# A change to a kernel

A Trainium2 kernel in Tile for eight cores. Each change is traced through the code before it is run; then its result is given, and at the end why.

## The inputs

From the reference program:

~~~python
D_MODEL = 1024
BATCH = 1
SEQ = 256
DEPTH = 2
D_MIX = D_MODEL
D_MLSTM = D_MIX // 2
D_S5 = D_MIX - D_MLSTM
MLSTM_HEADS = 4
MLSTM_HEAD_DIM = D_MLSTM // MLSTM_HEADS
MLSTM_CHUNK = 64
CONV_WIDTH = 4
S5_GROUP = 16
S5_GROUPS = D_S5 // S5_GROUP
S5_STATE = 64
D_FF_DENSE = 2816
N_EXPERTS = 8
TOP_K = 2
D_FF_EXPERT = 3584
N_DENSE = (DEPTH + 1) // 2
N_MOE = DEPTH // 2
RMS_EPS = 1e-6
PROJ_SPLITS = (D_MLSTM, 2 * D_MLSTM, 3 * D_MLSTM, 4 * D_MLSTM,
               4 * D_MLSTM + MLSTM_HEADS, 4 * D_MLSTM + 2 * MLSTM_HEADS)
PROJ_COLS = 4 * D_MLSTM + 2 * MLSTM_HEADS + D_S5
kernel_name = "hybrid_mlstm_s5_moe_trunk"
~~~

The reference program's inputs, by name, type and shape, before any split over the cores:

~~~text
x: bfloat16 [1, 256, 1024]
norm_mix: bfloat16 [2, 1024]
w_in: bfloat16 [2, 1024, 2568]
conv_qk: bfloat16 [2, 4, 1024]
b_igate: bfloat16 [2, 4]
b_fgate: bfloat16 [2, 4]
norm_mlstm: bfloat16 [2, 512]
s5_a_re: bfloat16 [2, 32, 64]
s5_a_im: bfloat16 [2, 32, 64]
s5_log_dt: bfloat16 [2, 32]
s5_b_re: bfloat16 [2, 32, 64, 16]
s5_b_im: bfloat16 [2, 32, 64, 16]
s5_c_re: bfloat16 [2, 32, 16, 64]
s5_c_im: bfloat16 [2, 32, 16, 64]
s5_d: bfloat16 [2, 512]
w_glu: bfloat16 [2, 512, 512]
norm_s5: bfloat16 [2, 512]
w_out: bfloat16 [2, 1024, 1024]
norm_ffn: bfloat16 [2, 1024]
ffn_w_gate: bfloat16 [1, 1024, 2816]
ffn_w_up: bfloat16 [1, 1024, 2816]
ffn_w_down: bfloat16 [1, 2816, 1024]
moe_w_router: bfloat16 [1, 1024, 8]
moe_b_router: bfloat16 [1, 8]
moe_w_gate: bfloat16 [1, 8, 1024, 3584]
moe_w_up: bfloat16 [1, 8, 1024, 3584]
moe_w_down: bfloat16 [1, 8, 3584, 1024]
norm_final: bfloat16 [1024]
~~~

## The kernel

This version passes the check below. Parts that the changes do not touch are left out, as marked.

~~~python
import math
from contextlib import ExitStack
import concourse.bass as bass
from concourse import mybir
F32 = mybir.dt.float32
F16 = mybir.dt.float16
BF16 = mybir.dt.bfloat16
ALU = mybir.AluOpType
ACT = mybir.ActivationFunctionType
AX = mybir.AxisListType
ENG = mybir.EngineType
CORES = ("core_a", "core_b", "hbm")
GROUPS = [list(range(8))]
EPS = 1e-6
L = 4
NCH = 256 // L
NGU = 7
NDN = 5
LNEXP = "natural_log_exp_and_others"
SILU = "silu_and_others"
GELU = "gelu_apprx_tanh_and_others"
EXP = "exp_and_others"
SOFTPLUS = "softplus"
# ... lines 24 to 36 left out
def kernel(tc, ins, outs):
    nc = tc.nc
    V, S, G, T, SP = nc.vector, nc.scalar, nc.gpsimd, nc.tensor, nc.sync
# ... lines 40 to 43 left out
    with es:
        es.enter_context(tc.manual_schedule(engines={ENG.PE, ENG.Activation, ENG.DVE, ENG.SP, ENG.Pool}))
        const = es.enter_context(tc.sbuf_pool(name="const", bufs=1))
        gus = [const.tile([128, 8, 896], BF16, name=f"gus{i}") for i in range(NGU)]
        dns = [const.tile([128, 4, 1024], BF16, name=f"dns{i}") for i in range(NDN - 1)]
        wbig = const.tile([128, 4112], BF16, name="wbig")
# ... lines 50 to 55 left out
        def ps(shape, name, dt=F32):
            return pss.tile(shape, dt, name=name, tag="s")
        def ft(name, tag=None, shape=(128, 256), dt=F32):
            return act.tile(list(shape), dt, name=name, tag=tag or name)
        behind = [None]
        def load(eng, out, in_):
            d = eng.dma_start(out=out, in_=in_)
            if behind[0] is not None:
                tc.add_manual_dep(d.ins, behind[0], mybir.DependencyInfo(mybir.DependencyClass.Sync, mybir.DependencyReason.DATA),
                                  reason="bulk loads leave the DMA engines to the send")
        xin = act.tile([128, 2, 1024], BF16, name="xin", tag="T4")
        for a in range(2):
            SP.dma_start(out=xin[:, a], in_=ins["x"][0, 128 * a:128 * a + 128, :])
        ldt = const.tile([128, 2, 2], BF16, name="ldt")
# ... lines 70 to 73 left out
        vr = const.tile([8, 128], BF16, name="vr")
        vrc = const.tile([16, 128], BF16, name="vrc")
        S.dma_start(out=vr[:], in_=ins["norm_mix"][0].rearrange("(k p) -> k p", p=128))
        cq = ins["conv_qk"][:, :, :].rearrange("l j c -> (l j) c")
        S.dma_start(out=vrc[0:8, :], in_=cq[:, bass.ds(head * 128, 128)])
        S.dma_start(out=vrc[8:16, :], in_=cq[:, bass.ds(head * 128 + 512, 128)])
        vr2 = const.tile([13, 128], BF16, name="vr2")
        NC_ = 514
        wraw, wglu, wout_raw, wif = [], [], [], []
        def load_mix(l, small=True):
            w = wbig[:].rearrange("p (k c) -> p k c", c=NC_)
            wi = ins["w_in"][l].rearrange("(k p) c -> p k c", p=128)
            def part(dst, n, off):
                load(SP, w[:, :, dst:dst + n], wi[:, :, bass.ds(off, n)])
            f8 = wp.tile([128, 8, 8], BF16, name=f"wif{l}", tag="wif")
# ... lines 89 to 97 left out
        def pick_gates(l):
            w, f8 = wraw[l], wif[l]
            for a in range(2):
                V.tensor_copy(w[:, :, 512 + a:513 + a], f8[:, :, bass.ds(head + 4 * a, 1)])
        def load_glu(l):
            g = wp.tile([128, 4, 512], BF16, name=f"wglu{l}", tag="wglu")
            load(SP, g[:], ins["w_glu"][l].rearrange("(k p) c -> p k c", p=128))
            wglu.append(g)
        def load_out(l):
            o = wp.tile([128, 8, 128], BF16, name=f"woutr{l}", tag="woutr")
            load(SP, o[:], ins["w_out"][l].rearrange("(k p) c -> p k c", p=128))
            wout_raw.append(o)
        load_mix(0)
        own = bass.ds(pid * 128, 128)
        SP.dma_start(out=vr2[0:2, 0:64], in_=ins["norm_mlstm"][:, :])
        SP.dma_start(out=vr2[0:2, 64:128], in_=ins["s5_d"][:, :])
        SP.dma_start(out=vr2[2:4, :], in_=ins["norm_ffn"][:, own])
        SP.dma_start(out=vr2[4:5, :], in_=ins["norm_mix"][1:2, own])
        SP.dma_start(out=vr2[5:13, :], in_=ins["norm_s5"][:, :].rearrange("l (k p) -> (l k) p", p=128))
        load_glu(0)
        load_out(0)
        xown = act.tile([128, 2, 128], BF16, name="xown")
        SP.dma_start(out=xown[:], in_=ins["x"][0][:, bass.ds(pid * 128, 128)].rearrange("(a p) d -> p a d", p=128))
        Q = G
        a_raw = const.tile([128, 2, 2, 2], BF16, name="a_raw")
        b_raw = const.tile([128, 2, 2, 2, 16], BF16, name="b_raw")
        c_raw = const.tile([64, 2, 2, 64], BF16, name="c_raw")
        def load_b(l, eng):
            for ci, kb in enumerate(("s5_b_re", "s5_b_im")):
                eng.dma_start(out=b_raw[:, ci, l], in_=ins[kb][l].rearrange("(j g) p h -> (g p) j h", g=2))
        id32 = const.tile([128, 128], F32, name="id32")
        G.memset(id32[:], 1.0)
        G.affine_select(out=id32[:], in_=id32[:], compare_op=ALU.is_equal, fill=0.0, base=0, pattern=[[-1, 128]], channel_multiplier=1)
        for ci, ka in enumerate(("s5_a_re", "s5_a_im")):
            Q.dma_start(out=a_raw[:, ci], in_=ins[ka][:, :, :].rearrange("l (j g) p -> (g p) l j", g=2))
        mi = const.tile([128, L + NCH], F32, name="mi")
# ... lines 134 to 136 left out
        for ci, kc in enumerate(("s5_c_re", "s5_c_im")):
            Q.dma_start(out=c_raw[:, ci], in_=ins[kc][:, :, :, :].rearrange("l g h p -> (g h) l p"))
        bg = const.tile([128, 2, 2], BF16, name="bg")
        S.dma_start(out=bg[:, 0], in_=ins["b_igate"][:, bass.ds(head, 1)].rearrange("l o -> (l o)").partition_broadcast(128))
        S.dma_start(out=bg[:, 1], in_=ins["b_fgate"][:, bass.ds(head, 1)].rearrange("l o -> (l o)").partition_broadcast(128))
# ... lines 142 to 145 left out
        if True:
            load(SP, fd[:, 0:2], ins["ffn_w_down"][0][0:256].rearrange("(k p) c -> p k c", p=128))
            load(SP, fd[0:96, 2], ins["ffn_w_down"][0][256:352])
        brt = const.tile([128, 8], BF16, name="brt")
        wr_raw = const.tile([128, 8, 8], BF16, name="wr_raw")
        nfin = const.tile([128, 128], BF16, name="nfin")
        if True:
            load_b(1, SP)
            load(SP, wr_raw[:], ins["moe_w_router"][0].rearrange("(k p) e -> p k e", p=128))
            load(SP, brt[:], ins["moe_b_router"][0].partition_broadcast(128))
            load(SP, nfin[:], ins["norm_final"][bass.ds(pid * 128, 128)].partition_broadcast(128))
        def load_gate(e):
            load(SP, gus[(e + 1) % NGU][:, :, 0:448], ins["moe_w_gate"][0, e].rearrange("(k p) c -> p k c", p=128))
        def load_up(e):
            wg = gus[(e + 1) % NGU]
            wu = ins["moe_w_up"][0, e].rearrange("(k p) c -> p k c", p=128)
            load(SP, wg[:, :, 512:896], wu[:, :, 0:384])
            load(SP, wg[:, :, 448:512], wu[:, :, 384:448])
        def load_gu(e):
            load_gate(e)
            load_up(e)
        def load_dn(e):
            wd = dns[(e + 1) % NDN]
            if e < NDN:
                G.memset(wd[64:128, 3], 0.0)
            load(SP, wd[:, 0:3], ins["moe_w_down"][0, e, 0:384].rearrange("(k p) c -> p k c", p=128))
            load(SP, wd[0:64, 3], ins["moe_w_down"][0, e, 384:448])
        idb = const.tile([128, 128], BF16, name="idb")
        V.tensor_copy(idb[:], id32[:])
        id16 = const.tile([128, 128], F16, name="id16")
        V.tensor_copy(id16[:], id32[:])
        oneb = const.tile([128, 128], BF16, name="oneb")
        V.memset(oneb[:], 1.0)
        one16 = const.tile([128, 128], F16, name="one16")
        V.memset(one16[:], 1.0)
        one32 = const.tile([128, 64], F32, name="one32")
        V.memset(one32[:], 1.0)
        z16 = const.tile([128, 512], F16, name="z16")
        V.memset(z16[:], 0.0)
        mhalf = const.tile([128, 1], F32, name="mhalf")
        V.memset(mhalf[:], -0.5)
        epst = const.tile([128, 3], F32, name="epst")
# ... lines 188 to 190 left out
        tri = const.tile([128, 128], F32, name="tri")
        G.memset(tri[:], 0.0)
        G.affine_select(out=tri[:], in_=tri[:], compare_op=ALU.is_ge, fill=1e30, base=0, pattern=[[1, 128]], channel_multiplier=-1)
        mC = const.tile([64, 4], F32, name="mC")
        G.memset(mC[:], 1.0)
        G.affine_select(out=mC[:], in_=mC[:], compare_op=ALU.is_ge, fill=0.0, base=0, pattern=[[-16, 4]], channel_multiplier=1)
        G.affine_select(out=mC[:], in_=mC[:], compare_op=ALU.is_ge, fill=0.0, base=15, pattern=[[16, 4]], channel_multiplier=-1)
        mem = gus[NGU - 1][:].rearrange("p k c -> p (k c)").bitcast(F16)
        abd, LC = mem[:, 0:2208], mem[:, 2208:4416]
        ct = wp.tile([128, 2, 2, 128], F16, name="ct")
# ... lines 201 to 203 left out
        trib = const.tile([128, 128], BF16, name="trib")
        G.memset(trib[:], 1.0)
        G.affine_select(out=trib[:], in_=trib[:], compare_op=ALU.is_gt, fill=0.0, base=0, pattern=[[1, 128]], channel_multiplier=-1)
        iosl = const.tile([128, 512], F16, name="iosl")
        G.iota(iosl[:], pattern=[[1, 512]], base=0, channel_multiplier=0, allow_small_or_imprecise_dtypes=True)
        io8 = const.tile([128, 8], F32, name="io8")
        G.iota(io8[:], pattern=[[1, 8]], base=0, channel_multiplier=0, allow_small_or_imprecise_dtypes=True)
        wt_ = [pswm.tile([128, 512], F32, name="pwarm")]
        def warm(n):
            for _ in range(n):
                T.matmul(wt_[0][:], lhsT=z16[:, 0:128], rhs=z16[:], start=True, stop=True)
        ssq0 = const.tile([128, 2], F32, name="ssq0")
        xsq0 = act.tile([128, 1024], BF16, name="xsq0", tag="T3")
# ... lines 217 to 225 left out
        vT = const.tile([128, 24], F32, name="vT")
        vT2 = const.tile([128, 13], F32, name="vT2")
# ... lines 228 to 231 left out
        def late_vectors():
            pv2 = ps([128, 13], "pv2", BF16)
            T.transpose(pv2[:], vr2[:], idb[0:13, 0:13])
            V.tensor_copy(vT2[:], pv2[:])
        warm(7)
        hx0 = act.tile([128, 8, 256], F16, name="hx0", tag="T2")
        def hx0_op(k):
            if k < 6:
                V.tensor_scalar(hx0[:, k], ptx[k // 4][:, k % 4], vT[:, k:k + 1], None, ALU.mult)
            else:
                S.activation(hx0[:, k], ptx[1][:, k - 4], ACT.Copy, scale=vT[:, k:k + 1])
        def rstd(ssq, r=None, raw=False):
            if r is None:
                r = act.tile([128, 2], F32, name="rtok", tag="rtok")
            if raw:
                G.tensor_scalar(r[:], ssq, 1.0 / 1024, EPS, ALU.mult, ALU.add)
                ssq = r[:]
            G.tensor_tensor(r[:], ssq, mhalf[:, 0:1].to_broadcast([128, 2]), ALU.pow)
            return r
        def rbcast(r):
            prb = ps([128, 256], "prb")
            for a in range(2):
                T.matmul(prb[:, 128 * a:128 * a + 128], lhsT=r[:, a:a + 1].to_broadcast([128, 128]), rhs=id32[:], start=True, stop=True)
            rb = ft("rb")
            S.activation(rb[:], prb[:], ACT.Copy)
            return rb
        NM = L + NCH
        MAGIC = 12582912.0
        sc = const.tile([128, 4, 2, NM], F32, name="sc")
        sc16 = const.tile([128, 4, 2, NCH], F16, name="sc16")
        mag = const.tile([128, 4, L], F32, name="mag")
        pw = const.tile([128, 4, 2, L], F32, name="pw")
        pw16 = const.tile([128, 4, 2, L], F16, name="pw16")
        fk = const.tile([128, 4, 2, L], F32, name="fk")
        a32 = const.tile([128, 2, 2, 2], F32, name="a32")
        adt = const.tile([128, 2, 2, 2], F32, name="adt")
        dt = const.tile([128, 2, 2], F32, name="dt")
        ph = const.tile([128, 4], F32, name="ph")
        pr = const.tile([128, 4], F32, name="pr")
        taus = [None, None]
        def s5_phase(l, between):
            q = slice(2 * l, 2 * l + 2)
            tau = wp.tile([128, 2, 2, NM], F32, name=f"tau{l}", tag="tau")
            tr = wp.tile([128, 2, 2, NM], F32, name=f"tr{l}", tag="D")
            V.tensor_tensor(tau[:, :, 0], mi[:, None, :].to_broadcast([128, 2, NM]), ph[:, q, None].to_broadcast([128, 2, NM]), ALU.mult)
            between()
            V.tensor_scalar(tau[:, :, 1], tau[:, :, 0], 0.25, None, ALU.add)
            between()
            V.tensor_scalar(tr[:], tau[:], MAGIC, MAGIC, ALU.add, ALU.subtract)
            between()
            V.tensor_tensor(tau[:], tau[:], tr[:], ALU.subtract)
            taus[l] = tau
        def s5_sin(l):
            S.activation(sc[:, 2 * l:2 * l + 2], taus[l][:], ACT.Sin, scale=6.283185)
        def s5_zoh(E, l):
# ... lines 287 to 289 left out
            zre = const.tile([128, 2], F32, name=f"zre{l}")
            E.tensor_scalar(zre[:], pw[:, q, 0, 0], -1.0, None, ALU.add)
            are, aim = a32[:, 0, l], a32[:, 1, l]
            tmp = const.tile([128, 6, 2], F32, name=f"tmpf{l}")
# ... lines 294 to 303 left out
            t1 = const.tile([128, 2, 2, L], F32, name=f"t1{l}")
# ... lines 305 to 311 left out
        rlam = const.tile([128, 2, 2], F32, name="rlam")
        def s5_copies(E, l):
            q = slice(2 * l, 2 * l + 2)
            E.tensor_copy(pw16[:, q], pw[:, q])
            E.tensor_copy(sc16[:, q], sc[:, q, :, L:])
        def bd(t, off, n):
            v = t[:, off:off + 2112].rearrange("p (j x) -> p j x", x=1056)[:, :, 0:1024]
            return v.rearrange("p j (c k m) -> p j c k m", c=2, k=L)[:, :, :, :, 0:n]
        at = lambda t, j, c, k: t[:, j * 1024 + c * 512 + k * 128:j * 1024 + c * 512 + k * 128 + 128]
        s5w = [None, None]
        def s5_a(E, l):
            m = [act.tile([128, 2, L, 16], F32, name=f"m{i}", tag=t) for i, t in enumerate(("P1", "P2", "Z", "tb"))]
# ... lines 324 to 335 left out
        def s5_bt(l):
            pt = []
            for j in range(2):
                p = ps([128, 2, L, 128], "ptr", F16)
                for c in range(2):
                    for k in range(L):
                        T.transpose(p[:, c, k], at(abd, j, c, k), id16[:])
                pt.append(p)
            return pt
        LB = mem[:, 4416:6464].rearrange("p (j c k m) -> p j c k m", j=2, c=2, k=L)
        def s5_be(pt):
            V.tensor_copy(LB[:, 0], pt[0][:])
            S.activation(LB[:, 1], pt[1][:], ACT.Copy)
        def s5_pad(E, l):
            cpad = act.tile([64, 2, 4, 64], BF16, name=f"cpad{l}")
            for c in range(2):
                E.tensor_tensor(cpad[:, c], c_raw[:, c, l, None, :].to_broadcast([64, 4, 64]), mC[:, :, None].to_broadcast([64, 4, 64]), ALU.mult)
            return cpad
        def s5_c(l, cpad):
            pc = ps([128, 2, 2, 64], "pct", BF16)
            for c in range(2):
                for j in range(2):
                    T.transpose(pc[:, c, j], cpad[:, c, 2 * j:2 * j + 2].rearrange("p a b -> p (a b)"), idb[0:64, 0:64])
            S.activation(ct[:, 0, :, 64:128], pc[:, 0], ACT.Copy)
            S.activation(ct[:, 1, :, 64:128], pc[:, 1], ACT.Copy, scale=-1.0)
        def s5_k(l):
            pk = ps([128, L, 128], "pk")
            for k in range(L):
                n = 0
                for j in range(2):
                    for c in range(2):
                        T.matmul(pk[:, k], lhsT=at(abd, j, c, k), rhs=ct[:, c, j], start=(n == 0), stop=(n == 3))
                        n += 1
            return pk
        def s5_d(l, pk):
            LK = mem[:, 6464:6976].rearrange("p (k m) -> p k m", k=L)
            dsk = act.tile([128, 1], F32, name="dsk", tag="dsk")
            V.memset(dsk[:], 0.0)
            V.tensor_copy(dsk[64:128], nmd(l)[64:128])
            V.scalar_tensor_tensor(LK[:, 0], id32[:], dsk[:, 0:1], pk[:, 0], ALU.mult, ALU.add)
            S.activation(LK[:, 1:], pk[:, 1:], ACT.Copy)
            return LK
        ccs = [None, None]
        def s5_e(E, l, part):
            sh2 = [128, 2, L, 32]
            u = [act.tile(sh2, F16, name=f"us{i}", tag=f"us{i}{part}") for i in range(2)]
            if part == 0:
                ccs[l] = act.tile([128, 2, 2, 32], F16, name="cc", tag="cc")
# ... lines 384 to 391 left out
        def s5_td(E, l):
            TD = wp.tile([128, 2, 2, NCH], F32, name=f"TD{l}", tag="TD")
            for j in range(2):
                E.tensor_scalar(TD[:, :, j], one32[:, None, 0:NCH].to_broadcast([128, 2, NCH]), mag[:, 2 * l + j, L - 1:L], None, ALU.mult)
            E.memset(TD[:, :, :, 0:1], 0.0)
            return TD
        def fold_weights(l):
            wo = wp.tile([128, 4, 128], F16, name=f"wo{l}", tag="wo")
            V.scalar_tensor_tensor(wo[:], wout_raw[l][:, 4:8], 0.5, g_s5(l)[:, :, None].to_broadcast([128, 4, 128]), ALU.mult, ALU.mult)
            return wo
        def fold_conv(l, E):
            cd = wp.tile([128, 2, 4, 128], F16, name=f"cd{l}", tag="cd")
            for a in range(2):
                for j in range(4):
                    c = 8 + 8 * a + 4 * l + j
                    E.tensor_scalar(cd[:, a, j], id16[:], vT[:, c:c + 1], None, ALU.mult)
            return cd
        def allgather(dst, src):
            with tc.collective(replica_groups=GROUPS, shared_outs=[dst[:]], sems=1) as cc:
                (recv,) = cc.sems
                inc = cc.remote_dma_broadcast_einops(dst[:], src[:], remote_sem=recv, repeat="R p f -> S p R f")
                behind[0] = cc.last_trigger.ins.name
                cc.wait_inc(recv, inc, acquire=[dst[:]])
        def alltoall(dst, src):
            with tc.collective(replica_groups=GROUPS, shared_outs=[dst[:]], sems=1) as cc:
                (recv,) = cc.sems
                inc = cc.remote_dma_broadcast_einops(dst[:], src, remote_sem=recv, rearrange="R p S f -> S p R f")
                behind[0] = cc.last_trigger.ins.name
                cc.wait_inc(recv, inc, acquire=[dst[:]])
        def share(d1, s1, d2, s2):
            with tc.collective(replica_groups=GROUPS, shared_outs=[d1[:], d2[:]], sems=2) as cc:
                ra, rb_ = cc.sems
                i1 = cc.remote_dma_broadcast_einops(d1[:], s1[:], remote_sem=ra, repeat="R p f -> S p R f")
                behind[0] = cc.last_trigger.ins.name
                i2 = cc.remote_dma_broadcast_einops(d2[:], s2[:], remote_sem=rb_, repeat="R p f -> S p R f")
                cc.wait_inc(ra, i1, acquire=[d1[:]])
                cc.wait_inc(rb_, i2, acquire=[d2[:]])
        def share_x(x16, x):
            xsq = act.tile([128, 256], BF16, name="xsq", tag="nsq")
            S.activation(xsq[:], x[:], ACT.Square)
            p = ps([128, 2], "pssq")
            for a in range(2):
                T.matmul(p[:, a:a + 1], lhsT=xsq[:, 128 * a:128 * a + 128], rhs=oneb[:, 0:1], start=True, stop=True)
            xs = const.tile([128, 2], F32, name="xs", tag="xs")
            S.activation(xs[:], p[:], ACT.Copy, scale=1.0 / 1024, bias=EPS / 8)
            xT = const.tile([128, 8, 256], F16, name="xT", tag="T1")
            xsa = const.tile([128, 8, 2], F32, name="xsa", tag="xsa")
            share(xT, x16, xsa, xs)
            return xT, xsa
        def ssq_of(xsa):
            ssq = act.tile([128, 2], F32, name="ssq", tag="ssq")
            V.reduce_sum(ssq[:], xsa[:].rearrange("p r a -> p a r"), axis=AX.X)
            return ssq[:]
        def mixer_body(l, hx, r, wm, cd, s5, hook):
# ... lines 446 to 458 left out
            xg = act.tile([128, 2, 256], F32, name="xg", tag="xg")
# ... lines 460 to 465 left out
            def uproj(k0, k1):
                for k in range(k0, k1):
                    T.matmul(pou[:, 0:256], lhsT=wm[:, k, 384:512], rhs=hx[:, k], start=(k == 0), stop=(k == 7))
            def vproj(a):
                for k in range(8):
                    T.matmul(pou[:, 256 + 128 * a:384 + 128 * a], lhsT=hx[:, k, 128 * a:128 * a + 128], rhs=wm[:, k, 256:384], start=(k == 0), stop=(k == 7))
# ... lines 472 to 475 left out
            pre = act.tile([128, 2, 260], F16, name="pre", tag="pre")
# ... lines 477 to 490 left out
            M = ft("M")
            V.tensor_tensor_scan(M[:], gg[:], gg[:], 0.0, ALU.max, ALU.max)
            qt = act.tile([128, 2, 256], F16, name="qt", tag="P1")
            S.activation(qt[:], pcv[:], ACT.Tanh, scale=0.5)
            gcol = act.tile([128, 2], F32, name="gcol", tag="gcol")
            S.activation(gcol[:], pgc[:], ACT.Copy)
            MD = act.tile([128, 2, 128], F32, name="MD", tag="MD")
            V.tensor_tensor(MD[:], M[:].rearrange("p (a t) -> p a t", a=2), tri[:, None, :].to_broadcast([128, 2, 128]), ALU.add)
            qk = act.tile([128, 2, 256], F16, name="qk", tag="qk")
# ... lines 500 to 502 left out
            D = act.tile([128, 384], F32, name="D", tag="D")
# ... lines 504 to 521 left out
            vv = act.tile([128, 2, 128], F16, name="vv", tag="vv")
# ... lines 523 to 527 left out
            so = act.tile([64, 256], F32, name="so", tag="so")
# ... lines 529 to 531 left out
            TD = s5[2]
            P1 = act.tile([128, 2, 2, NCH], F32, name="P1", tag="P1")
            P2 = act.tile([128, 2, 2, NCH], F32, name="P2", tag="P2")
            cosb = sc[:, None, 2 * l:2 * l + 2, 1, L:].to_broadcast([128, 2, 2, NCH])
            sinb = sc[:, 2 * l:2 * l + 2, 0, L:]
            sd = act.tile([128, 384], F16, name="sd", tag="sd")
# ... lines 538 to 548 left out
            em = act.tile([128, 2], F32, name="em", tag="em")
# ... lines 550 to 557 left out
            LK = s5[1]
            for a in range(2):
                T.matmul(ptm[:, 2, a:a + 1], lhsT=nsq[:, 128 * a:128 * a + 128], rhs=oneb[:, 0:1], start=True, stop=True)
            dn = act.tile([128, 2], F32, name="dn", tag="dn")
# ... lines 562 to 565 left out
            rr = act.tile([128, 2], F32, name="rr", tag="rr")
            G.tensor_tensor(rr[:], dn[:], mhalf[:, 0:1].to_broadcast([128, 2]), ALU.pow)
            Z = act.tile([128, 2, 2, NCH], F16, name="Z16", tag="Z16")
            fl = lambda t: t.rearrange("p a b c -> p (a b c)")
            V.tensor_tensor_scan(fl(Z[:]), fl(TD[:]), fl(P1[:]), 0.0, ALU.mult, ALU.add)
            py = ps([128, 256], "py")
# ... lines 572 to 575 left out
            R1 = act.tile([128, 2, 2, NCH], F16, name="R1", tag="R1")
            R2 = act.tile([128, 2, 2, NCH], F16, name="R2", tag="R2")
# ... lines 578 to 581 left out
            XP = act.tile([128, 2, 2, NCH], F16, name="XP", tag="XP")
# ... lines 583 to 585 left out
            A1 = act.tile([64, 256], F32, name="A1", tag="xg")
# ... lines 587 to 594 left out
            pay = act.tile([128, 256], F16, name=f"pay{l}", tag="pay")
            V.tensor_tensor(pay[0:64], prr[0:64], A1[:], ALU.mult)
            S.activation(pay[64:128], py[64:128], ACT.Gelu_apprx_tanh)
            ev = act.tile([128, 8, 256], F16, name=f"ev{l}", tag="T2")
            allgather(ev, pay)
            return ev, pay
        def mixer_out(l, ev, xc, wo, g):
            evr = ev[:].rearrange("p (a b) t -> p a b t", b=2)
            hg = act.tile([128, 8, 256], F16, name="hg", tag="T3")
            hmT, gT = hg[:, 0:4], hg[:, 4:8]
            for c in range(2):
                for b in range(2):
                    V.tensor_copy(gT[64 * b:64 * b + 64, 2 * c:2 * c + 2], evr[64:128, 2 * c:2 * c + 2, b])
            for b in range(2):
                V.tensor_copy(hmT[64 * b:64 * b + 64], evr[0:64, :, b])
            yy = act.tile([128, 8, 256], F16, name="yy", tag="T4")
            ysT = yy[:, 0:4]
            ysq = yy[:, 4:8].bitcast(BF16)
            for o2 in range(2):
                pz = ps([128, 2, 256], "pz")
                for o in range(2):
                    for k in range(4):
                        oo = 2 * o2 + o
                        T.matmul(pz[:, o], lhsT=wglu[l][:, k, 128 * oo:128 * oo + 128], rhs=gT[:, k], start=(k == 0), stop=(k == 3))
                sg = act.tile([128, 2, 256], F16, name="sg", tag=("pre", "qk")[o2])
                S.activation(sg[:], pz[:], ACT.Tanh, scale=0.5)
                o = slice(2 * o2, 2 * o2 + 2)
                V.scalar_tensor_tensor(ysT[:, o], sg[:], 1.0, gT[:, o], ALU.add, ALU.mult)
                V.tensor_tensor(ysq[:, o], ysT[:, o], ysT[:, o], ALU.mult)
            S.preload_act_table_set(LNEXP)
            px, px2 = ps([128, 256], "px"), ps([128, 256], "px2")
            for k in range(4):
                T.matmul(px[:], lhsT=wout_raw[l][:, k], rhs=hmT[:, k], start=(k == 0), stop=(k == 3))
            pq = ps([128, 256], "pq")
            for k in range(4):
                T.matmul(pq[:], lhsT=oneb[:], rhs=ysq[:, k], start=(k == 0), stop=(k == 3))
            for k in range(4):
                T.matmul(px2[:], lhsT=wo[:, k], rhs=ysT[:, k], start=(k == 0), stop=(k == 3))
            r5 = ft("r5", "gg")
            S.activation(r5[:], pq[:], ACT.Ln, scale=0.25 / 512, bias=epst[:, 0:1])
            S.activation(r5[:], r5[:], ACT.Exp, scale=-0.5)
            xA = ft("xA", "M")
            V.tensor_tensor(xA[:], px[:], xc, ALU.add)
            V.tensor_tensor(r5[:], px2[:], r5[:], ALU.mult)
            xn = const.tile([128, 256], F32, name=f"xmix{l}", tag="xB")
            V.tensor_tensor(xn[:], xA[:], r5[:], ALU.add)
            x16 = const.tile([128, 256], F16, name="x16", tag="x16")
            V.tensor_scalar(x16[:], xn[:], g, None, ALU.mult)
            return xn, x16
# ... lines 644 to 666 left out
        nbf = const.tile([128, 2], F32, name="nbf")
        V.tensor_scalar(nbf[:], bg[:, 1], -1.0, None, ALU.mult)
        r0 = rstd(ssq0[:], raw=True)
        lam = const.tile([128, 2, 2, 2], F32, name="lam")
# ... lines 671 to 699 left out
        xc0 = const.tile([128, 256], F32, name="xc0", tag="xA_")
# ... lines 701 to 712 left out
        x1, x16 = mixer_out(0, ev, xc0[:], wo0, go_ffn(0))
        xT1, xsa = share_x(x16, x1)
# ... lines 715 to 724 left out
        H = act.tile([128, 3, 256], F16, name="H", tag="D")
# ... lines 726 to 737 left out
        for i in range(3):
            m = 128 if i < 2 else 96
            gu_ = act.tile([128, 2, 256], F32, name="gu", tag="xg")
# ... lines 741 to 745 left out
        par = act.tile([128, 8, 256], F16, name="par", tag="T3")
# ... lines 747 to 757 left out
        rcv = act.tile([128, 8, 256], F16, name="rcv", tag="T2")
# ... lines 759 to 766 left out
        x2 = const.tile([128, 256], F32, name="x2", tag="xA_")
        V.tensor_tensor(x2[:], pm2[:], x1[:], ALU.add)
        x16 = const.tile([128, 256], F16, name="x16b", tag="x16")
        V.tensor_scalar(x16[:], x2[:], go_mix, None, ALU.mult)
        xT2, xsa = share_x(x16, x2)
        load_gu(2)
        load_gu(3)
        load_gate(4)
        LK1 = s5_d(1, s5_k(1))
# ... lines 776 to 784 left out
        warm(8)
        x3, x16 = mixer_out(1, ev, x2[:], wo1, go_ffn(1))
        xT3, xsa = share_x(x16, x3)
        x3_16 = const.tile([128, 256], F16, name="x3_16")
        V.tensor_copy(x3_16[:], x3[:])
        warm(10)
        es2.close()
        load_up(4)
        load_gu(5)
        load_dn(4)
        load_gu(6)
        NS = 512
        mp = es.enter_context(tc.sbuf_pool(name="mp", bufs=1))
# ... lines 798 to 800 left out
        def ps(shape, name, dt=F32):
            return psm.tile(shape, dt, name=name, tag="s")
        S.preload_act_table_set(SILU)
        gps = [ps([128, 2, 256], f"gps{i}") for i in range(4)]
        Ya = psd.tile([128, 4, 256], F32, name="Ya")
        Yb = psd.tile([128, 4, 256], F32, name="Yb")
        ptt = [t[:].rearrange("p a b -> p (a b)").bitcast(F16).rearrange("p (k q) -> p k q", q=128)[:, 0:8] for t in (Ya, Yb)]
        Hs = [mp.tile([128, 4, 256], BF16, name=f"H{i}") for i in range(2)]
        ssq = mp.tile([128, 2], F32, name="ssqm")
        V.reduce_sum(ssq[:], xsa[:].rearrange("p r a -> p a r"), axis=AX.X)
        r = mp.tile([128, 2], F32, name="rm")
        rstd(ssq[:], r)
        T.matmul(gps[1][:], lhsT=z16[:, 0:128], rhs=z16[:], start=True, stop=True)
        plg = gps[0][:, 0, 0:16].rearrange("p (a e) -> p a e", a=2)
        for a in range(2):
            for k in range(8):
                T.matmul(plg[:, a], lhsT=xT3[:, k, 128 * a:128 * a + 128], rhs=wr_raw[:, k], start=(k == 0), stop=(k == 7))
        for a in range(2):
            for k in range(8):
                T.transpose(ptt[a][:, k], xT3[:, k, 128 * a:128 * a + 128], id16[:])
        lg = mp.tile([128, 2, 8], F32, name="lg")
        for a in range(2):
            V.scalar_tensor_tensor(lg[:, a], plg[:, a], r[:, a:a + 1], brt[:], ALU.mult, ALU.add)
        mx = mp.tile([128, 2, 8], F32, name="mx")
        ix = mp.tile([128, 2, 8], mybir.dt.uint32, name="ix")
        for a in range(2):
            V.max(mx[:, a], lg[:, a])
        for a in range(2):
            V.max_index(ix[:, a], mx[:, a], lg[:, a])
        xtok = mp.tile([128, 2, 8, 128], BF16, name="xtok")
        for a in range(2):
            S.activation(xtok[:, a], ptt[a], ACT.Copy, scale=r[:, a:a + 1])
        ixf = mp.tile([128, 2, 2], F32, name="ixf")
        V.tensor_copy(ixf[:], ix[:, :, 0:2])
        EE = mp.tile([128, 2, 2, 8], F32, name="EE")
        sh4 = [128, 2, 2, 8]
        V.tensor_tensor(EE[:], io8[:, None, None, :].to_broadcast(sh4), ixf[:, :, :, None].to_broadcast(sh4), ALU.is_equal)
        Mk = mp.tile([128, 2, 8], BF16, name="Mk")
        V.tensor_tensor(Mk[:], EE[:, :, 0], EE[:, :, 1], ALU.add)
        pcn = gps[2][:, 0, 0:24].rearrange("p (a e) -> p a e", a=3)
        T.matmul(pcn[:, 0], lhsT=trib[:], rhs=Mk[:, 0], start=True, stop=True)
        T.matmul(pcn[:, 1], lhsT=oneb[:], rhs=Mk[:, 0], start=True, stop=False)
        T.matmul(pcn[:, 1], lhsT=trib[:], rhs=Mk[:, 1], start=False, stop=True)
        T.matmul(pcn[:, 2], lhsT=oneb[:], rhs=Mk[:, 0], start=True, stop=False)
        T.matmul(pcn[:, 2], lhsT=oneb[:], rhs=Mk[:, 1], start=False, stop=True)
        cnt = mp.tile([128, 3, 8], F32, name="cnt")
        V.tensor_copy(cnt[:], pcn)
        pe = mp.tile([128, 2, 8], F32, name="pe")
        V.scalar_tensor_tensor(pe[:], cnt[:, 0:2], 1.0, Mk[:], ALU.add, ALU.mult)
        ci = mp.tile([1, 2, 8], mybir.dt.int32, name="ci")
        V.tensor_scalar(ci[:, 0], cnt[0:1, 2], 1.0, None, ALU.max)
        V.tensor_scalar(pe[:], pe[:], -1.0, None, ALU.add)
        base = mp.tile([128, 2, 8], F32, name="base")
        Pe = mp.tile([128, 3, 2, 256], BF16, name="Pe")
        def onehot(e):
            for a in range(2):
                (V if e < 2 else G).tensor_scalar(Pe[:, e % 3, a], iosl[:, 0:256], pe[:, a, e:e + 1], None, ALU.is_equal)
        onehot(0)
        V.tensor_tensor_scan(base[:, 1], one32[:, 0:8], cnt[:, 2], 0.0, ALU.mult, ALU.add)
        V.tensor_tensor(base[:, 0], base[:, 1], cnt[:, 2], ALU.subtract)
        V.tensor_copy(ci[:, 1], base[0:1, 0])
        why = "counts are sums of one-hot rows clamped to at least 1 and offsets are their prefix sums"
        ld = lambda eng, ap, lo, hi: nc.values_load_multi_w_load_instructions(
            ap, engines=[eng], min_val=lo, max_val=hi, skip_runtime_bounds_check_because=why)[1]
        nreg = {en: ld(en, ci[0:1, 0], 1, 256) for en in (ENG.PE, ENG.Activation, ENG.DVE)}
        YT = mp.tile([128, 8, 768], F16, name="YT")
        XGs = [mp.tile([128, 8, 256], BF16, name=f"XG{i}") for i in range(3)]
        sls = [mp.tile([128, 2, 256], F16, name=f"slm{i}") for i in range(2)]
        su = mp.tile([128, 2, 256], F16, name="su")
        Yt = mp.tile([128, 8, 256], F16, name="Yt")
        for t in (*sls, su):
            G.memset(t[:], 0.0)
        G.memset(Yt[:], 0.0)
        one = (1, 1)
        def setn(e):
            T.move_shape([T.shape_register(e % 4)], [((1, nreg[ENG.PE][e]), one, one, one)])
        def gather(e):
            sr = T.shape_register(e % 4)
            XG = XGs[e % 3]
            for k in range(8):
                for a in range(2):
                    T.matmul((Ya, Yb)[k // 4][:, k % 4].shape_from_register(sr), lhsT=xtok[:, a, k], rhs=Pe[:, e % 3, a].shape_from_register(sr), start=(a == 0), stop=(a == 1))
            for eng, en, Y, h, f in ((S, ENG.Activation, Ya, 0, lambda o, i: S.activation(o, i, ACT.Copy)), (V, ENG.DVE, Yb, 4, lambda o, i: V.tensor_copy(o, i))):
                q = eng.shape_register(e % 2)
                eng.move_shape([q], [((1, nreg[en][e]), (256, 4), one, one)])
                f(XG[:, h:h + 4].shape_from_register(q), Y[:].shape_from_register(q))
        def gu(e, grp):
            w, XG, H = gus[(e + 1) % NGU], XGs[e % 3], Hs[e % 2]
            sr = T.shape_register(e % 4)
            for dst, sl, ti in (((0, 0, 0), (0, 1, 1), (1, 0, 4), (1, 1, 5)) if grp == 0 else ((2, 0, 2), (2, 1, 3), (3, 0, 6))):
                for k in range(8):
                    T.matmul(gps[dst][:, sl].shape_from_register(sr), lhsT=w[:, k, 128 * ti:128 * ti + 128],
                             rhs=XG[:, k].shape_from_register(sr), start=(k == 0), stop=(k == 7))
            sl_ = sls[grp]
            en = S.shape_register(2)
            S.move_shape([en], [((1, nreg[ENG.Activation][e]), (256, 2), one, one)])
            S.activation(sl_[:].shape_from_register(en), gps[2 * grp][:].shape_from_register(en), ACT.Silu)
            if grp == 0:
                V.tensor_tensor(H[:, 0:2], sl_[:], gps[1][:], ALU.mult)
            else:
                e1 = S.shape_register(3)
                S.move_shape([e1], [((1, nreg[ENG.Activation][e]), one, one, one)])
                S.activation(su[:, 0].shape_from_register(e1), gps[3][:, 0].shape_from_register(e1), ACT.Copy)
                S.activation(su[0:64, 1].shape_from_register(e1), gps[2][64:128, 1].shape_from_register(e1), ACT.Copy)
                V.tensor_tensor(H[:, 2:4], sl_[:], su[:], ALU.mult)
        def down(e):
            wd, H = dns[(e + 1) % NDN], Hs[e % 2]
            sr = T.shape_register(e % 4)
            for d in range(8):
                for i in range(4):
                    T.matmul((Ya, Yb)[d // 4][:, d % 4].shape_from_register(sr), lhsT=wd[:, i, 128 * d:128 * d + 128],
                             rhs=H[:, i].shape_from_register(sr), start=(i == 0), stop=(i == 3))
            for eng, en, Y, h, f in ((S, ENG.Activation, Ya, 0, lambda o, i: S.activation(o, i, ACT.Copy)), (V, ENG.DVE, Yb, 4, lambda o, i: V.tensor_copy(o, i))):
                q = eng.shape_register(3)
                eng.move_shape([q], [((1, nreg[en][e]), (256, 4), one, one)])
                f(Yt[:, h:h + 4].shape_from_register(q), Y[:].shape_from_register(q))
        def compact(e):
            V.tensor_copy(YT[:, :, bass.ds(oreg[e], 256)], Yt[:])
        p12 = mp.tile([128, 2, 2], F32, name="p12")
        def gates():
            dd = mp.tile([128, 2], F32, name="ddm")
            V.tensor_tensor(dd[:], mx[:, :, 1], mx[:, :, 0], ALU.subtract)
            S.activation(dd[:], dd[:], ACT.Tanh, scale=0.5)
            V.tensor_scalar(p12[:, :, 1], dd[:], 0.5, 0.5, ALU.mult, ALU.add)
            V.tensor_scalar(p12[:, :, 0], dd[:], -0.5, 0.5, ALU.mult, ALU.add)
        Wt = mp.tile([128, 4, 256], F16, name="Wt")
        pos = mp.tile([128, 2, 2], F32, name="pos")
        Pm = mp.tile([128, 2, NS], F16, name="Pm")
        Pa = mp.tile([128, 2, NS], F16, name="Pa")
        def positions():
            V.tensor_tensor(cnt[:, 0:2], cnt[:, 0:2], base[:, None, 0].to_broadcast([128, 2, 8]), ALU.add)
            prd = mp.tile([128, 2, 2, 8], F32, name="prd")
            V.tensor_tensor(prd[:], EE[:], cnt[:, 0:2, None, :].to_broadcast(sh4), ALU.mult)
            V.reduce_sum(pos[:], prd[:], axis=AX.X)
        def scatter(a):
            for q in range(2):
                V.tensor_scalar(Pm[:, q], iosl[:], pos[:, a, q:q + 1], p12[:, a, q:q + 1], ALU.is_equal, ALU.mult)
            G.tensor_tensor(Pa[:, a], Pm[:, 0], Pm[:, 1], ALU.add)
        def scatter_t():
            pw_ = ps([128, 4, 256], "pwt", F16)
            for c in range(4):
                for a in range(2):
                    T.transpose(pw_[:, c, 128 * a:128 * a + 128], Pa[:, a, 128 * c:128 * c + 128], id16[:])
            S.activation(Wt[:], pw_[:], ACT.Copy)
# ... lines 945 to 984 left out
        ysl = mp.tile([128, 4, 128], F16, name="ysl")
# ... lines 986 to 992 left out
        xf = mp.tile([128, 256], F16, name="xf")
        xfs = mp.tile([128, 2], F32, name="xfs")
        fsq = mp.tile([128, 2, 128], BF16, name="fsq")
# ... lines 996 to 999 left out
        xfa = mp.tile([128, 8, 2], F32, name="xfa")
        V.tensor_scalar(xfs[:], xfs[:], 1.0 / 1024, EPS / 8, ALU.mult, ALU.add)
        share(xall, xf, xfa, xfs)
        fr = mp.tile([128, 2], F32, name="fr")
# ... lines 1004 to 1012 left out
~~~

## The check

Each version is built for the chip and then run in the instruction-level simulator with its race detector on. The run must end, and the outputs must be finite and agree with the reference within bounds. A version can fail by a data race, a semaphore race, a deadlock, NaN or inf, wrong values, a read of memory that it has not written, or a refusal by the build. The simulator fills memory that was never written with NaN and refuses most reads of bytes that still belong to an earlier tile. Tile gives a tile its slot at its first write; tiles of one tag take their slots in the order in which the code first writes them, while other ready work may be reordered; a deadlock over slots is found when the kernel is built.

## Change 1, to the kernel above

~~~diff
--- before.py
+++ after.py
@@ -147,11 +147,11 @@
             load(SP, fd[:, 0:2], ins["ffn_w_down"][0][0:256].rearrange("(k p) c -> p k c", p=128))
             load(SP, fd[0:96, 2], ins["ffn_w_down"][0][256:352])
         brt = const.tile([128, 8], BF16, name="brt")
-        wr_raw = const.tile([128, 8, 8], BF16, name="wr_raw")
+        wr_own = const.tile([128, 8], BF16, name="wr_own")
         nfin = const.tile([128, 128], BF16, name="nfin")
         if True:
             load_b(1, SP)
-            load(SP, wr_raw[:], ins["moe_w_router"][0].rearrange("(k p) e -> p k e", p=128))
+            load(SP, wr_own[:], ins["moe_w_router"][0][own, :])
             load(SP, brt[:], ins["moe_b_router"][0].partition_broadcast(128))
             load(SP, nfin[:], ins["norm_final"][bass.ds(pid * 128, 128)].partition_broadcast(128))
         def load_gate(e):
@@ -159,17 +159,16 @@
         def load_up(e):
             wg = gus[(e + 1) % NGU]
             wu = ins["moe_w_up"][0, e].rearrange("(k p) c -> p k c", p=128)
-            load(SP, wg[:, :, 512:896], wu[:, :, 0:384])
-            load(SP, wg[:, :, 448:512], wu[:, :, 384:448])
+            load(SP, wg[:, :, 448:896], wu)
         def load_gu(e):
             load_gate(e)
             load_up(e)
         def load_dn(e):
             wd = dns[(e + 1) % NDN]
             if e < NDN:
-                G.memset(wd[64:128, 3], 0.0)
-            load(SP, wd[:, 0:3], ins["moe_w_down"][0, e, 0:384].rearrange("(k p) c -> p k c", p=128))
-            load(SP, wd[0:64, 3], ins["moe_w_down"][0, e, 384:448])
+                G.memset(wd[0:64, 3], 0.0)
+            load(SP, wd[:, 0:3], ins["moe_w_down"][0, e, 64:448].rearrange("(k p) c -> p k c", p=128))
+            load(SP, wd[64:128, 3], ins["moe_w_down"][0, e, 0:64])
         idb = const.tile([128, 128], BF16, name="idb")
         V.tensor_copy(idb[:], id32[:])
         id16 = const.tile([128, 128], F16, name="id16")
@@ -203,9 +202,9 @@
         V.memset(LC[:], 0.0)
         trib = const.tile([128, 128], BF16, name="trib")
         G.memset(trib[:], 1.0)
-        G.affine_select(out=trib[:], in_=trib[:], compare_op=ALU.is_gt, fill=0.0, base=0, pattern=[[1, 128]], channel_multiplier=-1)
+        G.affine_select(out=trib[:], in_=trib[:], compare_op=ALU.is_ge, fill=0.0, base=0, pattern=[[1, 128]], channel_multiplier=-1)
         iosl = const.tile([128, 512], F16, name="iosl")
-        G.iota(iosl[:], pattern=[[1, 512]], base=0, channel_multiplier=0, allow_small_or_imprecise_dtypes=True)
+        G.iota(iosl[:], pattern=[[1, 512]], base=1, channel_multiplier=0, allow_small_or_imprecise_dtypes=True)
         io8 = const.tile([128, 8], F32, name="io8")
         G.iota(io8[:], pattern=[[1, 8]], base=0, channel_multiplier=0, allow_small_or_imprecise_dtypes=True)
         wt_ = [pswm.tile([128, 512], F32, name="pwarm")]
@@ -422,8 +421,8 @@
             with tc.collective(replica_groups=GROUPS, shared_outs=[d1[:], d2[:]], sems=2) as cc:
                 ra, rb_ = cc.sems
                 i1 = cc.remote_dma_broadcast_einops(d1[:], s1[:], remote_sem=ra, repeat="R p f -> S p R f")
+                i2 = cc.remote_dma_broadcast_einops(d2[:], s2[:], remote_sem=rb_, repeat="R p f -> S p R f")
                 behind[0] = cc.last_trigger.ins.name
-                i2 = cc.remote_dma_broadcast_einops(d2[:], s2[:], remote_sem=rb_, repeat="R p f -> S p R f")
                 cc.wait_inc(ra, i1, acquire=[d1[:]])
                 cc.wait_inc(rb_, i2, acquire=[d2[:]])
         def share_x(x16, x):
@@ -437,6 +436,26 @@
             xT = const.tile([128, 8, 256], F16, name="xT", tag="T1")
             xsa = const.tile([128, 8, 2], F32, name="xsa", tag="xsa")
             share(xT, x16, xsa, xs)
+            return xT, xsa
+        def share_moe(x16, x):
+            xsq = act.tile([128, 256], BF16, name="xsq", tag="nsq")
+            S.activation(xsq[:], x[:], ACT.Square)
+            p = ps([128, 2, 16], "pssq")
+            for a in range(2):
+                T.matmul(p[:, 1, 8 * a:8 * a + 8], lhsT=x16[:, 128 * a:128 * a + 128], rhs=wr_own[:], start=True, stop=True)
+            pt = ps([128, 2, 128], "pxt", F16)
+            for a in range(2):
+                T.transpose(pt[:, a], x16[:, 128 * a:128 * a + 128], id16[:])
+            for a in range(2):
+                T.matmul(p[:, 0, a:a + 1], lhsT=xsq[:, 128 * a:128 * a + 128], rhs=oneb[:, 0:1], start=True, stop=True)
+            xs = const.tile([128, 18], F32, name="xsm")
+            S.activation(xs[:, 2:18], p[:, 1], ACT.Copy)
+            S.activation(xs[:, 0:2], p[:, 0, 0:2], ACT.Copy, scale=1.0 / 1024, bias=EPS / 8)
+            xt = const.tile([128, 256], F16, name="xt16")
+            V.tensor_copy(xt[:], pt[:].rearrange("p a d -> p (a d)"))
+            xT = const.tile([128, 8, 256], F16, name="xT", tag="T1")
+            xsa = const.tile([128, 8, 18], F32, name="xsam")
+            share(xsa, xs, xT, xt)
             return xT, xsa
         def ssq_of(xsa):
             ssq = act.tile([128, 2], F32, name="ssq", tag="ssq")
@@ -771,7 +790,6 @@
         xT2, xsa = share_x(x16, x2)
         load_gu(2)
         load_gu(3)
-        load_gate(4)
         LK1 = s5_d(1, s5_k(1))
         warm(2)
         hx = xT2
@@ -784,12 +802,12 @@
         wo1 = fold_weights(1)
         warm(8)
         x3, x16 = mixer_out(1, ev, x2[:], wo1, go_ffn(1))
-        xT3, xsa = share_x(x16, x3)
+        xall3, xsa = share_moe(x16, x3)
         x3_16 = const.tile([128, 256], F16, name="x3_16")
         V.tensor_copy(x3_16[:], x3[:])
         warm(10)
         es2.close()
-        load_up(4)
+        load_gu(4)
         load_gu(5)
         load_dn(4)
         load_gu(6)
@@ -804,32 +822,22 @@
         gps = [ps([128, 2, 256], f"gps{i}") for i in range(4)]
         Ya = psd.tile([128, 4, 256], F32, name="Ya")
         Yb = psd.tile([128, 4, 256], F32, name="Yb")
-        ptt = [t[:].rearrange("p a b -> p (a b)").bitcast(F16).rearrange("p (k q) -> p k q", q=128)[:, 0:8] for t in (Ya, Yb)]
         Hs = [mp.tile([128, 4, 256], BF16, name=f"H{i}") for i in range(2)]
-        ssq = mp.tile([128, 2], F32, name="ssqm")
-        V.reduce_sum(ssq[:], xsa[:].rearrange("p r a -> p a r"), axis=AX.X)
+        for b in (1, 2, 3):
+            T.matmul(gps[b][:], lhsT=z16[:, 0:128], rhs=z16[:], start=True, stop=True)
+        ss = mp.tile([128, 18], F32, name="ssm")
+        V.reduce_sum(ss[:], xsa[:].rearrange("p r a -> p a r"), axis=AX.X)
         r = mp.tile([128, 2], F32, name="rm")
-        rstd(ssq[:], r)
-        T.matmul(gps[1][:], lhsT=z16[:, 0:128], rhs=z16[:], start=True, stop=True)
-        plg = gps[0][:, 0, 0:16].rearrange("p (a e) -> p a e", a=2)
-        for a in range(2):
-            for k in range(8):
-                T.matmul(plg[:, a], lhsT=xT3[:, k, 128 * a:128 * a + 128], rhs=wr_raw[:, k], start=(k == 0), stop=(k == 7))
-        for a in range(2):
-            for k in range(8):
-                T.transpose(ptt[a][:, k], xT3[:, k, 128 * a:128 * a + 128], id16[:])
+        rstd(ss[:, 0:2], r)
         lg = mp.tile([128, 2, 8], F32, name="lg")
         for a in range(2):
-            V.scalar_tensor_tensor(lg[:, a], plg[:, a], r[:, a:a + 1], brt[:], ALU.mult, ALU.add)
+            V.scalar_tensor_tensor(lg[:, a], ss[:, 2 + 8 * a:10 + 8 * a], r[:, a:a + 1], brt[:], ALU.mult, ALU.add)
         mx = mp.tile([128, 2, 8], F32, name="mx")
         ix = mp.tile([128, 2, 8], mybir.dt.uint32, name="ix")
         for a in range(2):
             V.max(mx[:, a], lg[:, a])
         for a in range(2):
             V.max_index(ix[:, a], mx[:, a], lg[:, a])
-        xtok = mp.tile([128, 2, 8, 128], BF16, name="xtok")
-        for a in range(2):
-            S.activation(xtok[:, a], ptt[a], ACT.Copy, scale=r[:, a:a + 1])
         ixf = mp.tile([128, 2, 2], F32, name="ixf")
         V.tensor_copy(ixf[:], ix[:, :, 0:2])
         EE = mp.tile([128, 2, 2, 8], F32, name="EE")
@@ -837,25 +845,24 @@
         V.tensor_tensor(EE[:], io8[:, None, None, :].to_broadcast(sh4), ixf[:, :, :, None].to_broadcast(sh4), ALU.is_equal)
         Mk = mp.tile([128, 2, 8], BF16, name="Mk")
         V.tensor_tensor(Mk[:], EE[:, :, 0], EE[:, :, 1], ALU.add)
-        pcn = gps[2][:, 0, 0:24].rearrange("p (a e) -> p a e", a=3)
+        pcn = gps[0][:, 0, 0:24].rearrange("p (a e) -> p a e", a=3)
         T.matmul(pcn[:, 0], lhsT=trib[:], rhs=Mk[:, 0], start=True, stop=True)
         T.matmul(pcn[:, 1], lhsT=oneb[:], rhs=Mk[:, 0], start=True, stop=False)
         T.matmul(pcn[:, 1], lhsT=trib[:], rhs=Mk[:, 1], start=False, stop=True)
         T.matmul(pcn[:, 2], lhsT=oneb[:], rhs=Mk[:, 0], start=True, stop=False)
         T.matmul(pcn[:, 2], lhsT=oneb[:], rhs=Mk[:, 1], start=False, stop=True)
+        ci = mp.tile([1, 2, 8], mybir.dt.int32, name="ci")
+        V.tensor_scalar(ci[:, 0], pcn[0:1, 2], 1.0, None, ALU.max)
+        pe = mp.tile([128, 2, 8], F32, name="pe")
+        V.tensor_tensor(pe[:], pcn[:, 0:2], Mk[:], ALU.mult)
         cnt = mp.tile([128, 3, 8], F32, name="cnt")
+        base = mp.tile([128, 2, 8], F32, name="base")
+        Pe = mp.tile([128, 3, 2, 256], F16, name="Pe")
+        def onehot(e):
+            for a in range(2):
+                (V if e < 2 else G).tensor_scalar(Pe[:, e % 3, a], iosl[:, 0:256], pe[:, a, e:e + 1], r[:, a:a + 1], ALU.is_equal, ALU.mult)
+        onehot(0)
         V.tensor_copy(cnt[:], pcn)
-        pe = mp.tile([128, 2, 8], F32, name="pe")
-        V.scalar_tensor_tensor(pe[:], cnt[:, 0:2], 1.0, Mk[:], ALU.add, ALU.mult)
-        ci = mp.tile([1, 2, 8], mybir.dt.int32, name="ci")
-        V.tensor_scalar(ci[:, 0], cnt[0:1, 2], 1.0, None, ALU.max)
-        V.tensor_scalar(pe[:], pe[:], -1.0, None, ALU.add)
-        base = mp.tile([128, 2, 8], F32, name="base")
-        Pe = mp.tile([128, 3, 2, 256], BF16, name="Pe")
-        def onehot(e):
-            for a in range(2):
-                (V if e < 2 else G).tensor_scalar(Pe[:, e % 3, a], iosl[:, 0:256], pe[:, a, e:e + 1], None, ALU.is_equal)
-        onehot(0)
         V.tensor_tensor_scan(base[:, 1], one32[:, 0:8], cnt[:, 2], 0.0, ALU.mult, ALU.add)
         V.tensor_tensor(base[:, 0], base[:, 1], cnt[:, 2], ALU.subtract)
         V.tensor_copy(ci[:, 1], base[0:1, 0])
@@ -865,12 +872,12 @@
         nreg = {en: ld(en, ci[0:1, 0], 1, 256) for en in (ENG.PE, ENG.Activation, ENG.DVE)}
         YT = mp.tile([128, 8, 768], F16, name="YT")
         XGs = [mp.tile([128, 8, 256], BF16, name=f"XG{i}") for i in range(3)]
-        sls = [mp.tile([128, 2, 256], F16, name=f"slm{i}") for i in range(2)]
-        su = mp.tile([128, 2, 256], F16, name="su")
+        sls = [mp.tile([128, 4, 256], F16, name=f"slm{i}") for i in range(2)]
         Yt = mp.tile([128, 8, 256], F16, name="Yt")
-        for t in (*sls, su):
+        for t in (*sls, Yt):
             G.memset(t[:], 0.0)
-        G.memset(Yt[:], 0.0)
+        for t in Hs:
+            G.memset(t[0:64, 3], 0.0)
         one = (1, 1)
         def setn(e):
             T.move_shape([T.shape_register(e % 4)], [((1, nreg[ENG.PE][e]), one, one, one)])
@@ -879,30 +886,31 @@
             XG = XGs[e % 3]
             for k in range(8):
                 for a in range(2):
-                    T.matmul((Ya, Yb)[k // 4][:, k % 4].shape_from_register(sr), lhsT=xtok[:, a, k], rhs=Pe[:, e % 3, a].shape_from_register(sr), start=(a == 0), stop=(a == 1))
+                    T.matmul((Ya, Yb)[k // 4][:, k % 4].shape_from_register(sr), lhsT=xall3[:, k, 128 * a:128 * a + 128], rhs=Pe[:, e % 3, a].shape_from_register(sr), start=(a == 0), stop=(a == 1))
             for eng, en, Y, h, f in ((S, ENG.Activation, Ya, 0, lambda o, i: S.activation(o, i, ACT.Copy)), (V, ENG.DVE, Yb, 4, lambda o, i: V.tensor_copy(o, i))):
                 q = eng.shape_register(e % 2)
                 eng.move_shape([q], [((1, nreg[en][e]), (256, 4), one, one)])
                 f(XG[:, h:h + 4].shape_from_register(q), Y[:].shape_from_register(q))
         def gu(e, grp):
-            w, XG, H = gus[(e + 1) % NGU], XGs[e % 3], Hs[e % 2]
+            w, XG, H, sl_ = gus[(e + 1) % NGU], XGs[e % 3], Hs[e % 2], sls[e % 2]
             sr = T.shape_register(e % 4)
-            for dst, sl, ti in (((0, 0, 0), (0, 1, 1), (1, 0, 4), (1, 1, 5)) if grp == 0 else ((2, 0, 2), (2, 1, 3), (3, 0, 6))):
+            for ti in (range(4) if grp == 0 else range(4, 7)):
                 for k in range(8):
-                    T.matmul(gps[dst][:, sl].shape_from_register(sr), lhsT=w[:, k, 128 * ti:128 * ti + 128],
+                    T.matmul(gps[ti // 2][:, ti % 2].shape_from_register(sr), lhsT=w[:, k, 128 * ti:128 * ti + 128],
                              rhs=XG[:, k].shape_from_register(sr), start=(k == 0), stop=(k == 7))
-            sl_ = sls[grp]
-            en = S.shape_register(2)
-            S.move_shape([en], [((1, nreg[ENG.Activation][e]), (256, 2), one, one)])
-            S.activation(sl_[:].shape_from_register(en), gps[2 * grp][:].shape_from_register(en), ACT.Silu)
             if grp == 0:
-                V.tensor_tensor(H[:, 0:2], sl_[:], gps[1][:], ALU.mult)
+                n = nreg[ENG.Activation][e]
+                e2, e1 = S.shape_register(2), S.shape_register(3)
+                S.move_shape([e2], [((1, n), (256, 2), one, one)])
+                S.move_shape([e1], [((1, n), one, one, one)])
+                for hi, d0, p0, b, q in ((0, 0, 64, 0, 0), (64, 0, 0, 0, 1), (64, 3, 0, 0, 0), (0, 2, 64, 1, 0), (64, 1, 0, 1, 0)):
+                    two = (hi, d0) in ((0, 0), (64, 1))
+                    o, i_ = (sl_[hi:hi + 64, d0:d0 + 2], gps[b][p0:p0 + 64, 0:2]) if two else (sl_[hi:hi + 64, d0], gps[b][p0:p0 + 64, q])
+                    S.activation(o.shape_from_register(e2 if two else e1), i_.shape_from_register(e2 if two else e1), ACT.Silu)
+                V.tensor_tensor(H[64:128, 3], sl_[64:128, 3], gps[1][64:128, 1], ALU.mult)
             else:
-                e1 = S.shape_register(3)
-                S.move_shape([e1], [((1, nreg[ENG.Activation][e]), one, one, one)])
-                S.activation(su[:, 0].shape_from_register(e1), gps[3][:, 0].shape_from_register(e1), ACT.Copy)
-                S.activation(su[0:64, 1].shape_from_register(e1), gps[2][64:128, 1].shape_from_register(e1), ACT.Copy)
-                V.tensor_tensor(H[:, 2:4], sl_[:], su[:], ALU.mult)
+                V.tensor_tensor(H[:, 0:2], sl_[:, 0:2], gps[2][:], ALU.mult)
+                V.tensor_tensor(H[:, 2], sl_[:, 2], gps[3][:, 0], ALU.mult)
         def down(e):
             wd, H = dns[(e + 1) % NDN], Hs[e % 2]
             sr = T.shape_register(e % 4)
~~~

### Trace

1. The diff in order.
 - `wr_raw` [128,8,8] becomes `wr_own` [128,8], loaded with `own`.
 - `load_up` becomes one DMA into columns 448:896.
 - `load_dn` rotates rows: 64:448 into slices 0..2, 0:64 into `wd[64:128, 3]`, zero in `wd[0:64, 3]`.
 - `trib` becomes inclusive and `iosl` starts at 1.
 - `share` takes `behind[0]` after its second send.
 - `share_moe` is new: tiles `xsm`, `xt16`, `xsam`, tag `T1`, two PSUM tiles of tag `s`.
 - `load_gate(4)` moves into a later `load_gu(4)`.
 - The router block, `ptt` and `xtok` go. Banks `gps[1..3]` are zeroed, `pcn` moves to `gps[0]`, and `Pe` is F16 scaled by `r`.
 - `sls` become [128,4,256], `su` goes, `Hs[.][0:64, 3]` is cleared.
 - `gather` takes `xall3`; `gu` is rewritten.

2. Router slice. `own = bass.ds(pid * 128, 128)` is set after `load_mix(0)`, before this load, and SP already indexes `norm_ffn` by it. `ins["moe_w_router"][0][own, :]` has shape [128,8], matching `wr_own`. `x16` holds the core's own 128 features in its partitions, so `lhsT=x16[:, 128a:...]` gives [token, 8] partial logits. `x16` was multiplied by `go_ffn(1)` in `mixer_out`, as the gathered tensor was. The eight partials sum to the full product.

3. Does `share_moe` read anything unwritten? `p` is [128,2,16]: `p[:, 1, 0:8]` and `p[:, 1, 8:16]` fill `p[:, 1]`; `p[:, 0, 0]` and `p[:, 0, 1]` fill what the second activation reads. Each matmul is a complete group with `start=True, stop=True`. The Trainium skill (PSUM) says `first_mm` clears bits and not data, so later starts in this bank leave earlier sums. `xs` columns 2:18 and 0:2 cover all 18. Both transposes fill `pt`; output and input are F16, with unit step and even length. `xt` takes 256 columns ordered (a, d).

4. The sends: `share(xsa, xs, xT, xt)` has shapes [128,8,18] from [128,18] and [128,8,256] from [128,256], fitting "R p f -> S p R f". Each send has its own semaphore, and `wait_inc(ra, i1, acquire=[d1[:]])` and its twin acquire the matching destination. `xsam` has its own tag. `xT` reuses `T1` under `shared_outs`, as earlier shares do.

5. Could the moved `behind[0]` make a cycle? SP loads now wait for the second send's trigger. Its sources, `xs` or `xt`, come from S, T and V before any following load. After `share_moe` the next loads are `load_gu(4)`, `load_gu(5)`, `load_dn(4)` and `load_gu(6)`, which fill expert weights only; nothing printed in the send needs them. No cycle follows.

6. Moved gate load: e=4 uses `gus[(4 + 1) % 7]`, slot 5. Both parts now load before the expert loop, and only `gu(4, .)` reads that expert's weights there. It closes.

7. Sums: `ss` is [128,18], reduced over r from "p r a -> p a r". Columns 0:2 go to `rstd`, whose power runs on Pool with SBUF operands. `ss[:, 2 + 8 * a:10 + 8 * a]` gives 2:10 and 10:18, exactly the logits. All SBUF inputs of that Vector instruction start at partition 0.

8. Counting. `affine_select` keeps 1 where q-p >= 0, so `trib` as lhsT counts tokens p <= m, inclusive. The first chosen token has count 1 and `iosl[0]` = 1: slot 0. A middle token with 6 before it has 7, and `iosl[6]` = 7. An unchosen token has `pe` = 0, matching no `iosl` value, since they start at 1. The last possible, 256, is `iosl[255]`. Does `positions()` shift by one? It adds `base` to inclusive `cnt`, and `scatter` compares against 1-based `iosl`; slot base+exclusive matches. Values to 512 are exact in F16.

9. Operand rules: `V.tensor_tensor(pe[:], pcn[:, 0:2], Mk[:], ...)` has one PSUM input, which the Trainium skill (PSUM) allows VectorE. `ci` reads only `pcn[0:1, 2]`. `onehot` has two pointer scalars, `pe` and `r`, both F32, satisfying the same-dtype rule. Pool's version touches SBUF only. `cnt` is copied after `onehot(0)` but before the scan that reads it.

10. Gather: `xall3[:, k, 128a:...]` is [token, d of rank k], `Pe` is [token, slot], and both are F16. The two accumulating matmuls give [d, slot] = x·r, replacing `xtok`'s scaling. With `ptt` gone, who writes `Ya` before it is read? The gather matmuls write n columns of slices 0..3, and the copies read n columns through `(256, 4)`; `XG` is read with n too.

11. Weight tiles in `gu`, ti of 128 columns: 0, 1, 2 are gate 0:128, 128:256, 256:384; 3 is gate 384:448 below and up 0:64 above; 4, 5, 6 are up 64:192, 192:320, 320:448. They land at `gps[ti // 2][:, ti % 2]`.
 - (0,0,64,0,0): gate 64:128 and 192:256 into `sl_[0:64, 0:2]`.
 - (64,0,0,0,1): gate 128:192 into `sl_[64:128, 0]`.
 - (64,3,0,0,0): gate 0:64 into `sl_[64:128, 3]`.
 - (0,2,64,1,0): gate 320:384 into `sl_[0:64, 2]`.
 - (64,1,0,1,0): gate 256:320 and 384:448 into `sl_[64:128, 1:3]`.
 So slices 0, 1, 2 hold gate 64:192, 192:320, 320:448, matching up in `gps[2]` and `gps[3][:, 0]`. The top of slice 3 holds gate 0:64 against up 0:64 in `gps[1][64:128, 1]`. This order equals the rotated rows of `wd`.

12. Full-width reads past n: the multiplies read 256 columns of `gps[1][64:128, 1]`, `gps[2]` and `gps[3][:, 0]`. The loop over `(1, 2, 3)` writes all 512 columns of each with zeros. `gps[0]` is not zeroed, but only register-shaped reads of n columns touch it after `pcn`. `sls` are cleared whole. `H[0:64, 3]` is read by `down` and is cleared by `G.memset(t[0:64, 3], 0.0)`; `wd[0:64, 3]` is cleared for e = 0..4, all five slots, and no later load writes it.

13. Bank and register hazards: S reads `gps[1]` and V then reads the same bank. Tile orders two engines on one bank within a tensor, so no collision. Registers 2 and 3 on S are set and consumed within group 0, before `down` resets 3 on the same engine. The step 256 suits both `sl_` and `gps`.

14. Slots: first writes of tag `s` run `gps[1]`, `gps[2]`, `gps[3]`, `gps[0]`. Four F32 banks plus `Ya` and `Yb` at two each make eight. `gps[1]` was first before as well, and its last use stays in group 0. Calls in the left-out loop are not visible.

15. Space: with each tile padded to 32 bytes, const grows by 96+512+576-96 = 1088 bytes, while `mp` loses 4096 of `xtok` and 1024 of `su` against 2048 more for `sls`. The const total cannot be formed.

16. No fault stands. Riskiest is the full-width read of `gps[2]` and `gps[3]`, closed by `for b in (1, 2, 3)`; next the half-partition permutation, which matches `load_dn` row for row. Residual doubt is const space and unseen uses of removed names. The forecast is a pass.

Verdict before the run: it passes the check (chance of passing: 86 in 100).

### Result

The version was refused by the build.

~~~text
AssertionError: this matmul with shape_from_register operands is refused. Verified on hardware, with 128 partitions in rhs and in out at tile_position (0, 0): bf16 without a perf_mode; fp8 DoubleRow / DoubleRowSwInterleave without is_transpose. Got perf_mode=None, rhs dtype float16, 128 partitions in rhs and 128 in out at (0, 0), is_transpose=false on TRN2
~~~

## Why change 1 failed

Another version passed the same check. Against the failing version (the hunks that bear on the fault; 3 others are left out):

~~~diff
--- before.py
+++ after.py
@@ -857,10 +857,14 @@
         V.tensor_tensor(pe[:], pcn[:, 0:2], Mk[:], ALU.mult)
         cnt = mp.tile([128, 3, 8], F32, name="cnt")
         base = mp.tile([128, 2, 8], F32, name="base")
-        Pe = mp.tile([128, 3, 2, 256], F16, name="Pe")
+        Pe = mp.tile([128, 3, 2, 256], BF16, name="Pe")
+        xtok = mp.tile([128, 2, 8, 128], BF16, name="xtok")
+        xa3 = xall3[:].rearrange("p k (a d) -> p a k d", a=2)
+        S.activation(xtok[:, 0], xa3[:, 0], ACT.Copy, scale=r[:, 0:1])
+        V.tensor_scalar(xtok[:, 1], xa3[:, 1], r[:, 1:2], None, ALU.mult)
         def onehot(e):
             for a in range(2):
-                (V if e < 2 else G).tensor_scalar(Pe[:, e % 3, a], iosl[:, 0:256], pe[:, a, e:e + 1], r[:, a:a + 1], ALU.is_equal, ALU.mult)
+                (V if e < 2 else G).tensor_scalar(Pe[:, e % 3, a], iosl[:, 0:256], pe[:, a, e:e + 1], None, ALU.is_equal)
         onehot(0)
         V.tensor_copy(cnt[:], pcn)
         V.tensor_tensor_scan(base[:, 1], one32[:, 0:8], cnt[:, 2], 0.0, ALU.mult, ALU.add)
@@ -886,7 +890,7 @@
             XG = XGs[e % 3]
             for k in range(8):
                 for a in range(2):
-                    T.matmul((Ya, Yb)[k // 4][:, k % 4].shape_from_register(sr), lhsT=xall3[:, k, 128 * a:128 * a + 128], rhs=Pe[:, e % 3, a].shape_from_register(sr), start=(a == 0), stop=(a == 1))
+                    T.matmul((Ya, Yb)[k // 4][:, k % 4].shape_from_register(sr), lhsT=xtok[:, a, k], rhs=Pe[:, e % 3, a].shape_from_register(sr), start=(a == 0), stop=(a == 1))
             for eng, en, Y, h, f in ((S, ENG.Activation, Ya, 0, lambda o, i: S.activation(o, i, ACT.Copy)), (V, ENG.DVE, Yb, 4, lambda o, i: V.tensor_copy(o, i))):
                 q = eng.shape_register(e % 2)
                 eng.move_shape([q], [((1, nreg[en][e]), (256, 4), one, one)])
~~~

The message names a matmul with `shape_from_register` operands, rhs float16, 128 partitions in rhs and in out, and no `perf_mode`. The printed register-shaped matmuls are in `gather`, `gu` and `down`. The last two take `XG` and `H` as rhs, both BF16. Only `gather` matches: `rhs=Pe[:, e % 3, a].shape_from_register(sr)`, after `Pe = mp.tile([128, 3, 2, 256], F16, name="Pe")` replaced BF16.

The change made the operands F16 because `lhsT=xall3[...]` is F16 and the scale `r` was folded into the one-hot. The deciding rule comes from the message: without a `perf_mode`, such a matmul is accepted with a bf16 rhs.

The build raises the assertion when it meets the first `gather` matmul, so nothing is simulated.

In the repair, `Pe` is BF16 again and holds exact ones, `onehot` drops `r`, and `xtok` is rebuilt in BF16 by scaling `xa3` with `r`. `gather` takes `lhsT=xtok[:, a, k]`. This cures the fault, since the refused operand type is gone and the scaling is kept. The kernel before the change was protected by its BF16 `Pe` and `xtok`.

On a chip. The build refuses this version, so no program exists and nothing reaches a chip.

The trace in hindsight. Step 10 went wrong: "`Pe` is [token, slot], and both are F16." It checked that the two operands agree and what they multiply to, and assumed that agreement makes a register-shaped matmul legal. Step 9, headed operand rules, covered Vector and Pool operands but no TensorE one, although step 1 had noted that `Pe` became F16.

Before the run, the printed code gave the warning: every printed rhs passed with `.shape_from_register(sr)` in the earlier kernel (`Pe`, `XG`, `H`) was BF16, while ordinary matmuls freely used F16. That contrast marks a form used with one dtype only; the exact restriction is the builder's rule, which the message states.

Step 15 also left out `ssm`: 72 bytes against 8 for `ssqm`, so 64 more in `mp`. The net there is 3008 bytes less. This does not alter the result.

To carry over. When a change alters the dtype of an operand of a `shape_from_register` matmul, check it against the forms the builder accepts: without a `perf_mode`, the rhs must be bf16, even where an ordinary matmul takes float16.
